# Transformer block with gated linear attention, gated MLP and feed-forward

A Trainium2 kernel in Tile, and a series of changes to it. Each change is traced through the code, then its result is given.

The kernel runs one block over 256 tokens: a layer norm, input projections, gated linear attention, a gated spatial MLP, an output projection and a gated feed-forward part. Each float32 operand of `mm3` is split into a float32r high and low part, and `mm3` adds three products in PSUM; some blocks replace plain products by products of tile sums that `sums` prepares. Weights stream through the 22 slots of tag `big` as raws and split parts, and the block functions only record steps that `start` (the first eight) and `pump` later consume in order, `pump` running the functions stored by `before` first and some of `jobs` afterwards. SP and Pool stay in program order throughout, the scalar engine does so for part of the run, and outside `start` the other engines' work may be reordered. Data dependencies are tracked per tile, so reads, writes and slot releases are ordered by generated semaphores.

## The inputs

The reference program's inputs, by name, type and shape:

~~~text
x: float32 [1, 256, 2048]
p: float32 [1, 1, 256, 256]
ln0_g: float32 [2048]
ln0_b: float32 [2048]
w_in: float32 [1, 2048, 14400]
b_in: float32 [1, 14400]
w_f2: float32 [1, 4, 16, 256]
b_f2: float32 [1, 4, 256]
gla_norm_g: float32 [1, 4, 512]
gmlp_ln_g: float32 [1, 4, 512]
gmlp_ln_b: float32 [1, 4, 512]
w_s: float32 [1, 4, 128, 128]
b_s: float32 [1, 4, 128]
w_o: float32 [1, 2048, 2048]
ln1_g: float32 [1, 2048]
ln1_b: float32 [1, 2048]
w_gu: float32 [1, 2048, 11264]
w_down: float32 [1, 5632, 2048]
w_pg: float32 [1, 2048, 2048]
b_pg: float32 [1, 2048]
w_pu: float32 [1, 256, 2048]
ln2_g: float32 [1, 2048]
ln2_b: float32 [1, 2048]
~~~

## The kernel

This version passes the check below. Parts that the changes do not touch are left out, as marked.

~~~python
from collections import deque
from contextlib import ExitStack
import concourse.bass as bass
import concourse.tile as tile
from concourse import mybir
from concourse.masks import make_identity
from concourse._compat import with_exitstack
F32 = mybir.dt.float32
F32R = mybir.dt.float32r
AF = mybir.ActivationFunctionType
ALU = mybir.AluOpType
P = 128
D = 2048
S = 256
NT = S // P
KT = D // P
CH = 64
NCH = S // CH
H = 4
DK = 256
DV = 512
R = 16
DFF = 5632
CB = 512
XC = 1024
KC = 2
S_V, S_OG, S_Z, S_U, S_GB, S_GA, S_WO, S_FF, S_DN = 0, 2, 2, 2, 2, 2, 2, 3, 2
SOON = 150
NSLOT = 22
NT2 = 7
ET = mybir.EngineType
ALPHA = 2.0 ** 0.25
EPS = 1e-5
TAU = 16.0
C_Q, C_K, C_V, C_OG, C_FG, C_U, C_Z, C_GA, C_GB = (
    0, 1024, 2048, 4096, 6144, 6208, 8256, 10304, 12352)
@with_exitstack
def block_kernel(ctx: ExitStack, tc: tile.TileContext, x, p, ln0_g, ln0_b, w_in, b_in, w_f2, b_f2,
                 gla_norm_g, gmlp_ln_g, gmlp_ln_b, w_s, b_s, w_o, ln1_g, ln1_b, w_gu, w_down,
                 w_pg, b_pg, w_pu, ln2_g, ln2_b, out):
    nc = tc.nc
    ctx.enter_context(tc.manual_schedule(engines={ET.SP, ET.Pool}))
    x, out = x[0], out[0]
    p, w_in, b_in, w_f2, b_f2 = p[0, 0], w_in[0], b_in[0], w_f2[0], b_f2[0]
    gla_g = gla_norm_g[0].rearrange("h v -> (h v)")
    gm_g = gmlp_ln_g[0].rearrange("h v -> (h v)")
    gm_b = gmlp_ln_b[0].rearrange("h v -> (h v)")
    w_s, b_s, w_o, w_gu, w_down = w_s[0], b_s[0], w_o[0], w_gu[0], w_down[0]
    w_pg, b_pg, w_pu = w_pg[0], b_pg[0], w_pu[0]
    ln1_g, ln1_b, ln2_g, ln2_b = ln1_g[0], ln1_b[0], ln2_g[0], ln2_b[0]
    const = ctx.enter_context(tc.tile_pool(name="const", bufs=1))
    big = ctx.enter_context(tc.tile_pool(name="big", bufs=NSLOT))
    tmp = ctx.enter_context(tc.tile_pool(name="tmp", bufs=4))
    sm = ctx.enter_context(tc.tile_pool(name="sm", bufs=4))
    pacc = ctx.enter_context(tc.tile_pool(name="pacc", bufs=5, space=bass.MemoryType.PSUM))
    paux = ctx.enter_context(tc.tile_pool(name="paux", bufs=3, space=bass.MemoryType.PSUM))
    def slot(name, dt=F32):
        return big.tile([P, 2048], dt, tag="big", name=name)
    def t2(name):
        return tmp.tile([P, CB], F32, tag="t2", name=name, bufs=NT2)
    def tr(name):
        return tmp.tile([P, CB], F32R, tag="t2", name=name, bufs=NT2)
    def aux(name):
        return paux.tile([P, 512], F32, tag="aux", name=name)
    def acc(name):
        return pacc.tile([P, CB], F32, tag="acc", name=name)
    class Feat:
        def __init__(self, name, per=8, lo_apart=True):
            self.name, self.per, self.tiles = name, per, {}
        def _tile(self, i):
            if i not in self.tiles:
                if self.per == 8:
                    self.tiles[i] = (slot(f"{self.name}h{i}", F32R), slot(f"{self.name}l{i}", F32R))
                else:
                    b = slot(f"{self.name}{i}", F32R)
                    self.tiles[i] = (b[:, :1024], b[:, 1024:])
            return self.tiles[i]
# ... lines 78 to 80 left out
        def group(self, k, n):
            o = (k % self.per) * S
            return tuple(x[:, o:o + n * S].rearrange("p (k s) -> p k s", s=S)
                         for x in self._tile(k // self.per))
    rows_t = {}
    def rowvec(key, src, c0, b):
        k = key, b // 2
        if k not in rows_t:
            rows_t[k] = tmp.tile([P, 2 * CB], F32, tag="bc", name=f"{key}{b // 2}", bufs=2)
            o = c0 + b // 2 * 2 * CB
            nc.sync.dma_start(rows_t[k], src[o:o + 2 * CB].partition_broadcast(P))
        return rows_t[k][:, b % 2 * CB:(b % 2 + 1) * CB]
    def row2(name, srcs, i, b):
        k = name, b // 2
        if k not in rows_t:
            rows_t[k] = slot(f"{name}r{b // 2}")
            for j, src in enumerate(srcs):
                o = b // 2 * 1024
                nc.sync.dma_start(rows_t[k][:, j * 1024:(j + 1) * 1024],
                                  src[o:o + 1024].partition_broadcast(P))
        return rows_t[k][:, i * 1024 + b % 2 * CB:i * 1024 + (b % 2 + 1) * CB]
    xs = [slot(f"xs{t}") for t in range(NT)]
    for t in range(NT):
        for c in range(D // XC):
            nc.sync.dma_start(xs[t][:, c * XC:(c + 1) * XC],
                              x[t * P:(t + 1) * P, c * XC:(c + 1) * XC])
    ident = const.tile([P, P], F32, name="ident")
    make_identity(nc, ident)
    mhalf = const.tile([P, 4], F32, name="mhalf")
    nc.vector.memset(mhalf, -0.5)
    warm = const.tile([P, 4], F32, name="warm")
    nc.scalar.activation(warm, mhalf, AF.Copy)
    ROW = {}
    cols = {}
    def load_rows(name, parts):
        rows = const.tile([P, P], F32, name=f"{name}_rows")
        nc.gpsimd.memset(rows, 0.0)
        cols[name] = const.tile([P, P], F32, name=f"{name}_cols")
        r0 = 0
        for key, src in parts:
            n = src.shape[0] // P
            eng = nc.scalar if name == "rows1" else nc.sync
            eng.dma_start(rows[r0:r0 + n, :], src.rearrange("(t q) -> t q", q=P))
            ROW[key] = (name, r0)
            r0 += n
        return rows
    ROWS1 = [("ln0g", ln0_g), ("ln0b", ln0_b)]
    ROWS2 = [("bqk", b_in[0:2048]), ("bf2", b_f2.rearrange("h d -> (h d)")), ("ln1g", ln1_g),
             ("ln1b", ln1_b), ("bs", b_s.rearrange("g i -> (g i)")), ("bfg", b_in[C_FG:C_FG + P])]
    rows1 = load_rows("rows1", ROWS1)
# ... lines 131 to 135 left out
    G = {}
# ... lines 137 to 140 left out
    pending = []
    def flush():
        while pending:
            pending.pop()()
    def run_jobs(n):
        with tc.high_priority(offset=SOON):
            while n > 0 and jobs:
                jobs.popleft()()
                n -= 1
    class Raw:
        def __init__(self):
            self.tile, self.left, self.name = None, 0, f"raw{len(halves)}"
    def add_half(raw, q, src, nk, ncol):
        halves.append((raw, q, src, nk, ncol))
        return len(halves)
    def add_step(split, use, need, free_raw=(), free_hl=None, hl=1):
        steps.append({"split": split, "use": use, "need": need, "free_raw": free_raw, "hl": hl,
                      "free_hl": 0, "out": None})
# ... lines 159 to 209 left out
    pre = {}
    def before(c, fn):
        pre.setdefault(c, []).append(fn)
    def later(n, fn):
        before(state["use"] + n, fn)
    def consume(c):
# ... lines 216 to 220 left out
    def pump(upto=None):
        end = len(steps) if upto is None else upto
        while state["use"] < end:
            c = state["use"]
            for fn in pre.pop(c, ()):
                fn()
            while True:
                if state["split"] <= c or split_ready():
                    if state["split"] < len(steps):
                        split_one()
                        while load_ready():
                            load_one()
                        continue
                break
            while load_ready():
                load_one()
            consume(c)
            run_jobs(2 if len(jobs) > 2 else 1)
    def wcols(w, c0, n=CB):
        return w[:, c0:c0 + n].rearrange("(kt p) c -> p kt c", p=P)
    def mm3(ps, xh, xl, wh, wl, start, stop, **kw):
        nc.tensor.matmul(ps, lhsT=xh, rhs=wh, start=start, stop=False, **kw)
        nc.tensor.matmul(ps, lhsT=xl, rhs=wh, start=False, stop=False, **kw)
        nc.tensor.matmul(ps, lhsT=xh, rhs=wl, start=False, stop=stop, **kw)
    def token_block(src, nk, xT, evac, name, held=None, halves=False):
        flush()
        st = {"w": {}}
        nchunk = (nk + KC - 1) // KC
        h0_, h1_ = held or (0, 0)
        def one(i, n, t, c0=0, c1=CB, ps=None):
            hi, lo = st["w"][i]
            ps = st["ps"][t] if ps is None else ps
            x = xT() if callable(xT) else xT
            for k in range(n):
                kk = i * KC + k
                xh, xl = x.at(kk, t * P, (t + 1) * P)
                mm3(ps[:, c0:c1], xh, xl, hi[:, k * CB + c0:k * CB + c1],
                    lo[:, k * CB + c0:k * CB + c1], kk == 0, kk == nk - 1)
        def size(i):
            return min(KC, nk - i * KC)
        def mk(i):
            def consume(hi, lo):
                if i == 0:
                    st["ps"] = [acc(f"{name}_{t}") for t in range(NT)]
                st["w"][i] = (hi, lo)
                keep = h0_ <= i < h1_
                final = i == nchunk - 1
                one(i, size(i), 0)
                if final:
                    if keep:
                        evac(0, st["ps"][0])
                    else:
                        jobs.append(lambda: evac(0, st["ps"][0]))
                if not keep:
                    one(i, size(i), 1)
                elif i == h1_ - 1 and halves:
                    for j in range(2):
                        ps = st["ps"][1] if j == 0 else acc(f"{name}_1b")
                        for ii in range(h0_, h1_):
                            one(ii, size(ii), 1, j * 256, (j + 1) * 256, ps)
                        evac(1, ps, half=j)
                elif i == h1_ - 1:
                    for ii in range(h0_, h1_):
                        one(ii, size(ii), 1)
                if final and not halves:
                    jobs.append(lambda: evac(1, st["ps"][1]))
            return consume
        for i in range(nchunk):
            keep = h0_ <= i < h1_
            n = add_chunk(src[:, i * KC:i * KC + size(i), :], size(i), CB, mk(i),
                          keep if keep else None)
            if keep and i == h1_ - 1:
                steps[n]["free_hl"] += h1_ - h0_
    def sums(xT, s, name):
        full = slot(f"{name}_full")
        per = xT.per
        for k in range(0, 2 * s, per):
            n = min(per, 2 * s - k)
            h, l = xT.group(k, n)
            nc.vector.tensor_tensor(out=full[:, k * S:(k + n) * S].rearrange("p (k s) -> p k s", s=S),
                                    in0=h.bitcast(F32), in1=l.bitcast(F32), op=ALU.add)
        v = full[:, :2 * s * S].rearrange("p (k o t m) -> p k o t m", o=2, t=2, m=P)
        a11, a12, a21, a22 = v[:, :, 0, 0], v[:, :, 1, 0], v[:, :, 0, 1], v[:, :, 1, 1]
        n = 4 * s * P
        f = slot(f"{name}_f")
        q = f[:, :n].rearrange("p (i k m) -> p i k m", i=4, m=P)
        nc.vector.scalar_tensor_tensor(out=q[:, 0], in0=a21, scalar=-1.0, in1=a22, op0=ALU.mult,
                                       op1=ALU.subtract)
        nc.vector.scalar_tensor_tensor(out=q[:, 1], in0=q[:, 0], scalar=-1.0, in1=a11, op0=ALU.mult,
                                       op1=ALU.subtract)
        nc.vector.tensor_tensor(out=q[:, 2], in0=a11, in1=a21, op=ALU.subtract)
        nc.vector.tensor_tensor(out=q[:, 3], in0=a12, in1=q[:, 1], op=ALU.subtract)
        if 2 * n <= 2048:
            w = slot(f"{name}_s", F32R)
            hi, lo = w[:, :n], w[:, 1024:1024 + n]
        else:
            hi, lo = slot(f"{name}_sh", F32R)[:, :n], slot(f"{name}_sl", F32R)[:, :n]
        nc.scalar.activation(hi, f[:, :n], AF.Copy)
        nc.vector.tensor_tensor(out=lo, in0=f[:, :n], in1=hi.bitcast(F32), op=ALU.subtract)
        return tuple(x.rearrange("p (i k m) -> p i k m", i=4, m=P) for x in (hi, lo))
    def pair_block(srcs, nk, xT, evacs, name, s, sT):
        npair = nk // 2
        st, B, wb = {}, {}, {}
# ... lines 324 to 390 left out
        def sc(i):
# ... lines 392 to 400 left out
            add_step(split, use, need_of[i])
        def sd(i):
            def use(w):
                mul("C12", [SX(0, i)], [W(w, 0)])
# ... lines 405 to 414 left out
        def std(i, c):
            def consume(hi, lo):
                w = [(hi[:, o * CB:(o + 1) * CB], lo[:, o * CB:(o + 1) * CB]) for o in range(2)]
                for t in range(NT):
                    mul(f"C{t + 1}{c + 1}", [X(i, 0, t), X(i, 1, t)], w)
                    done(f"C{t + 1}{c + 1}")
            add_chunk(srcs[c][:, 2 * i:2 * i + 2, :], 2, CB, consume)
        c0 = [(lambda i=i: std(i, 0)) for i in range(s, npair)]
        c1 = [(lambda i=i: std(i, 1)) for i in range(s, npair)]
        if s:
            todo = [lambda i=i: sa(i) for i in range(s)] + [flush]
            todo += [lambda i=i: sb(i) for i in range(s)]
            todo.append(c0.pop(0))
            todo += [lambda i=i: sc(i) for i in range(s)]
            todo.append(c0.pop(0))
            todo += [lambda i=i: sd(i) for i in range(s)]
            for i in range(s):
                if c0:
                    todo.append(c0.pop(0))
                todo.append(lambda i=i: se(i))
                if len(c1) > 2 or not c0:
                    todo.append(c1.pop(0))
            todo += c0 + c1
        else:
            todo = [flush] + [f for x in zip(c0, c1) for f in x]
        for f in todo[:-1]:
            f()
        pending.append(todo[-1])
    def soon(n, fn):
        before(len(steps) + n, fn)
    def pairs(w, c0, xT, evac, name, s, sT, bs=(0, 2), vecs=(), raw=None, hl=5):
        for b in bs:
            before(len(steps), lambda: limit.update(raw=raw or max(s + 2, 3), hl=hl))
            for key, src, o in vecs:
                soon(8, lambda key=key, src=src, o=o, b=b: rowvec(key, src, o, b))
            pair_block((wcols(w, c0 + b * CB), wcols(w, c0 + (b + 1) * CB)), KT, xT,
                       (evac(b), evac(b + 1)), f"{name}{b}", s, sT)
    def rstd_of(var, n, name, eps_scale=None):
        v = sm.tile([P, 4], F32, tag="rs", name=f"{name}_v", bufs=6)
        if eps_scale is None:
            nc.vector.tensor_scalar(out=v[:, :n], in0=var, scalar1=EPS, scalar2=None, op0=ALU.add)
        else:
            nc.vector.tensor_scalar(out=v[:, :n], in0=var, scalar1=eps_scale, scalar2=EPS,
                                    op0=ALU.mult, op1=ALU.add)
        r = sm.tile([P, 4], F32, tag="rs", name=f"{name}_r", bufs=6)
        nc.gpsimd.tensor_tensor(out=r[:, :n], in0=v[:, :n], in1=mhalf[:, :n], op=ALU.pow)
        return r
    def ln_stats_part(stats, j, src):
        nc.vector.bn_stats(out=stats[:, j, :], in_=src)
    def ln_finish(stats, n, name):
        mv = sm.tile([P, 2], F32, tag="mv", name=f"{name}_mv", bufs=6)
        nc.vector.bn_aggr(out=mv, in_=stats[:, :n, :])
        return mv, rstd_of(mv[:, 1:2], 1, name)
    def stats_tile(name):
        return sm.tile([P, 4, 6], F32, tag="st", name=name, bufs=6)
    def transpose4(src, name):
        ps = aux(name)
        for i in range(4):
            nc.tensor.transpose(ps[:, i * P:(i + 1) * P], src[:, i * P:(i + 1) * P], ident)
        return ps
    def split_to(src, xT, k0, t, eng=nc.vector):
        oh, ol = (x[:, :, t * P:(t + 1) * P] for x in xT.group(k0, 4))
        pv = src.rearrange("p (k s) -> p k s", s=P)
        nc.scalar.activation(oh, pv, AF.Copy)
        eng.tensor_tensor(out=ol, in0=pv, in1=oh.bitcast(F32), op=ALU.subtract)
# ... lines 480 to 485 left out
    def turn_gain(ps, key, c, name, eng):
# ... lines 487 to 490 left out
        return a
    def ln_turn(src, xT, t, c, key, name):
        ps = transpose4(src[t][:, c * CB:(c + 1) * CB], f"{name}_ps{t}_{c}")
        a = turn_gain(ps, key, c, f"{name}_{t}_{c}", nc.scalar if c == 3 else nc.vector)
        split_to(a, xT, c * 4, t)
    def pair_ps(src, k0, name):
        ps = aux(f"{name}_ps{k0}")
# ... lines 498 to 502 left out
    def pair_gain(ps, k0, key, name, eng):
        a = t2(f"{name}_{k0}")
        for i in range(2):
            sl = slice(i * S, (i + 1) * S)
            affine(eng, a[:, sl], ps[:, sl], key, k0 + i)
        return a
    def pair_split(a, xT, k0):
        xh, xl = xT.at(k0, 0, 2 * S)
        nc.scalar.activation(xh, a, AF.Copy)
        nc.vector.tensor_tensor(out=xl, in0=a, in1=xh.bitcast(F32), op=ALU.subtract)
    def ln_norm(src, dst, st, name):
        mv, r = ln_finish(st, 4, name)
        nc.vector.tensor_scalar(out=dst, in0=src, scalar1=mv[:, 0:1], scalar2=r[:, 0:1],
                                op0=ALU.subtract, op1=ALU.mult)
    def residual(g, b, c, name):
        gt, bt = (row2(name, (g, b), i, c) for i in range(2))
        for t in range(NT):
            y = h0[t][:, c * CB:(c + 1) * CB]
            nc.gpsimd.tensor_tensor(out=y, in0=y, in1=gt, op=ALU.mult)
            nc.gpsimd.tensor_tensor(out=y, in0=y, in1=bt, op=ALU.add)
    h0 = xs
    h0T = Feat("h0T")
    st0 = [stats_tile(f"st0_{t}") for t in range(NT)]
    def turn_rows(name, rows):
        ps = aux(f"{name}_ps")
        nc.tensor.transpose(ps[:, :P], rows, ident)
        nc.scalar.activation(cols[name], ps[:, :P], AF.Copy)
# ... lines 530 to 533 left out
    wsT = tuple(const.tile([P, 512], F32R, name=f"wsT{i}") for i in range(2))
    def wf_job():
        wf = G["wf"] = slot("wf")[:64, :H * DK]
        nc.gpsimd.memset(wf, 0.0)
        for h in range(H):
            nc.sync.dma_start(wf[h * R:(h + 1) * R, h * DK:(h + 1) * DK], w_f2[h])
    def ws_load():
        ws = G["ws"] = t2("ws")
        nc.sync.dma_start(ws.rearrange("p (g j) -> p g j", g=4), w_s.rearrange("g i j -> i g j"))
    def ws_job():
        ws = G["ws"]
        ps = aux("wsT_ps")
        for g in range(4):
            nc.tensor.transpose(ps[:, g * P:(g + 1) * P], ws[:, g * P:(g + 1) * P], ident)
        wt = t2("wsT")
        nc.scalar.activation(wt, ps, AF.Copy)
        nc.vector.memset(wt.rearrange("p (g i) -> p g i", g=4)[CH:P, :, 0:CH], 0.0)
        nc.scalar.activation(wsT[0], wt, AF.Copy)
        nc.vector.tensor_tensor(out=wsT[1], in0=wt, in1=wsT[0].bitcast(F32), op=ALU.subtract)
    def s0():
        return G["s0"]
    def v_evac(b):
        def evac(t, ps, add=None):
            if "v" not in G:
                G["v"] = [[slot(f"v{i}_{tt}", F32R) for tt in range(NT)] for i in range(2)]
            a = t2(f"av{b}_{t}")
            if add is not None:
                nc.vector.tensor_tensor(out=a, in0=ps, in1=add, op=ALU.add)
                ps = a
            nc.vector.tensor_tensor(out=a, in0=ps, in1=rowvec("bv", b_in, C_V, b), op=ALU.add)
            vh, vl = (x[t][:, b * CB:(b + 1) * CB] for x in G["v"])
            nc.scalar.activation(vh, a, AF.Copy)
            nc.vector.tensor_tensor(out=vl, in0=a, in1=vh.bitcast(F32), op=ALU.subtract)
        return evac
    for b in range(2):
        token_block(wcols(w_in, C_V + b * CB), KT, h0T, v_evac(b), f"v{b}", held=(0, 2) if b == 0 else None)
    if S_V:
        before(len(steps) - 8, lambda: limit.update(raw=4))
        before(len(steps) - 5, lambda: G.update(s0=sums(h0T, S_V, "sv")))
        pairs(w_in, C_V, h0T, v_evac, "v", S_V, s0, (2,), [("bv", b_in, C_V)])
        flush()
        before(len(steps), lambda: limit.update(raw=3, hl=4))
    else:
        for b in range(2, 4):
            token_block(wcols(w_in, C_V + b * CB), KT, h0T, v_evac(b), f"v{b}")
    for c in range(4):
        before(40 + 4 * c, lambda c=c: residual(ln0_g, ln0_b, c, "ln0"))
    before(10, lambda: G.update(rows2=load_rows("rows2", ROWS2)))
    before(28, lambda: turn_rows("rows2", G["rows2"]))
    before(24, wf_job)
    before(26, ws_load)
    before(36, ws_job)
    def start():
        mv, r, nb = [None] * NT, [None] * NT, [None] * NT
        def stats(t, c0, c1):
            for c in range(c0, c1):
                ln_stats_part(st0[t], c, xs[t][:, c * CB:(c + 1) * CB])
        def norm_dve(t):
            nb[t] = sm.tile([P, 1], F32, tag="nb", name=f"ln0_nb{t}")
            nc.vector.scalar_tensor_tensor(out=nb[t], in0=mv[t][:, 0:1], scalar=-1.0,
                                           in1=r[t][:, 0:1], op0=ALU.mult, op1=ALU.mult)
            nc.vector.tensor_scalar(out=h0[t][:, :1024], in0=h0[t][:, :1024], scalar1=mv[t][:, 0:1],
                                    scalar2=r[t][:, 0:1], op0=ALU.subtract, op1=ALU.mult)
        def norm_act(t):
            for c in (2, 3):
                sl = slice(c * CB, (c + 1) * CB)
                nc.scalar.activation(h0[t][:, sl], h0[t][:, sl], AF.Identity, bias=nb[t],
                                     scale=r[t][:, 0:1])
        def quad(t, c=0):
            return transpose4(h0[t][:, c * CB:(c + 1) * CB], f"h0t_ps{t}_{c}")
        ahead(4, 0)
        banks = [acc(f"init{i}") for i in range(5)]
        for j in range(4):
            for i in range(5):
                nc.tensor.matmul(banks[i][:, j * P:(j + 1) * P], lhsT=ident, rhs=ident,
                                 start=j == 0, stop=j == 3, skip_group_check=True)
        turn_rows("rows1", rows1)
        keep_busy(12, "busy1")
        stats(0, 0, 4)
        mv[0], r[0] = ln_finish(st0[0], 4, "ln0_0")
        stats(1, 0, 2)
        norm_dve(0)
        norm_act(0)
        q0 = quad(0)
        keep_busy(20, "busy2")
        stats(1, 2, 4)
        mv[1], r[1] = ln_finish(st0[1], 4, "ln0_1")
        a0 = turn_gain(q0, "ln0", 0, "h0t_0", nc.vector)
        norm_dve(1)
        ahead(4, 1)
        split_to(a0, h0T, 0, 0, nc.gpsimd)
        q1 = quad(1)
        ps = pair_ps(h0, 4, "h0t")
        a1 = turn_gain(q1, "ln0", 0, "h0t_1", nc.vector)
        ahead(4, 2)
        a = pair_gain(ps, 4, "ln0", "h0t", nc.scalar)
        split_to(a1, h0T, 0, 1, nc.gpsimd)
        pair_split(a, h0T, 4)
        consume(0)
        for c in range(1, 8):
            k0 = 2 * c + 4
            if k0 < KT:
                ps = pair_ps(h0, k0, "h0t")
            consume(c)
            if c == 1:
                norm_act(1)
            if k0 < KT:
                a = pair_gain(ps, k0, "ln0", "h0t", nc.vector if c % 2 else nc.scalar)
                ahead(c + 4, c + 2)
                pair_split(a, h0T, k0)
            else:
                ahead(c + 4, c + 3)
    with tc.manual_schedule():
        start()
    fgT = const.tile([64, S], F32, name="fgT")
# ... lines 649 to 663 left out
    def decay_logits():
# ... lines 665 to 667 left out
        for i in range(4):
# ... lines 669 to 673 left out
            for j in range(2):
                tl = 2 * i + j
                pj = ps[:, j * S:(j + 1) * S]
                nc.scalar.activation(lg[:, tl * S:(tl + 1) * S], pj, AF.Abs,
                                     bias=col("bf2", tl))
                nc.vector.tensor_scalar(out=mn[:, tl * S:(tl + 1) * S], in0=pj,
                                        scalar1=col("bf2", tl), scalar2=0.0,
                                        op0=ALU.add, op1=ALU.min)
    def decay_log(i):
        lg = G["dec"][1]
        sl = slice((i % 2) * 1024, (i % 2 + 1) * 1024)
        if i < 2:
            nc.scalar.activation(lg[:, sl], lg[:, sl], AF.Exp, scale=-1.0)
        else:
            nc.scalar.activation(lg[:, sl], lg[:, sl], AF.Ln, bias=1.0)
    def decay_scan(tl):
        mn, lg = G["dec"]
        for n in range(NCH):
            a = slice(tl * S + n * CH, tl * S + (n + 1) * CH)
            nc.vector.tensor_tensor_scan(out=mn[:, a], data0=mn[:, a], data1=lg[:, a],
                                         initial=0.0, op0=ALU.add, op1=ALU.subtract)
    def decay_ends():
        cum = G["dec"][0].rearrange("p (t n c) -> p t n c", n=NCH, c=CH)
        be = const.tile([P, 8, NCH], F32, name="be")
        nc.vector.tensor_copy(be, cum[:, :, :, CH - 1])
        es = const.tile([P, 8, NCH, NCH], F32, name="es")
        nc.vector.memset(es, 0.0)
        for m in range(NCH - 1):
            nc.vector.tensor_copy(es[:, :, m, m + 1], be[:, :, m + 1])
            for n in range(m + 2, NCH):
                nc.vector.tensor_tensor(out=es[:, :, m, n], in0=es[:, :, m, n - 1], in1=be[:, :, n],
                                        op=ALU.add)
        G["es"], G["be"] = es, be
        later(3, lambda: nc.scalar.activation(es, es, AF.Exp, scale=1.0 / TAU))
    def decay_exp(i):
        (mn, lg), be = G["dec"], G["be"]
        n = 4 * NCH
        sl = slice(i * 1024, (i + 1) * 1024)
        bev = be.rearrange("p t n -> p (t n)")[:, i * n:(i + 1) * n].unsqueeze(2).broadcast_to([P, n, CH])
        m = mn[:, sl].rearrange("p (g c) -> p g c", c=CH)
        nc.vector.tensor_tensor(out=m, in0=bev, in1=m, op=ALU.subtract)
        later(3, lambda: nc.scalar.activation(lg[:, sl], mn[:, sl], AF.Exp, scale=1.0 / TAU))
    def decay_steps():
        later(2, decay_logits)
        for i, n in enumerate((4, 5, 7, 8)):
            later(n, lambda i=i: decay_log(i))
        for i in range(8):
            later(9 + i, lambda i=i: decay_scan(i))
        later(17, decay_ends)
        for i in range(2):
            later(18 + 2 * i, lambda i=i: decay_exp(i))
    def feat_block(c0, evac, name):
        st = {}
        src = wcols(w_in, c0)
        def mk(i):
            def consume(hi, lo):
                if i == 0:
                    st["ps"] = [pacc.tile([P, CB], F32, tag="acc", name=f"{name}_{t}")
                                for t in range(2)]
                for k in range(KC):
                    kk = i * KC + k
                    for f in range(4):
                        o = k * CB + f * P
                        ps = st["ps"][f // 2][:, (f % 2) * S:(f % 2 + 1) * S]
                        mm3(ps, hi[:, o:o + P], lo[:, o:o + P], *h0T.at(kk),
                            kk == 0 and f % 2 == 0, kk == KT - 1, skip_group_check=True)
                if i == KT // KC - 1:
                    for f in range(2):
                        jobs.append(lambda f=f: evac(f, st["ps"][f]))
# ... lines 743 to 746 left out
        def evac(f, ps):
            for j in range(2):
                tl = b * 4 + f * 2 + j
                nc.scalar.activation(G["qk"][0][:, tl * S:(tl + 1) * S], ps[:, j * S:(j + 1) * S],
                                     AF.Identity, bias=col("bqk", tl))
        return evac
    def k_evac(b):
        def evac(f, ps):
            for j in range(2):
                tl = b * 4 + f * 2 + j
                nc.vector.scalar_tensor_tensor(
                    out=G["qk"][1][:, tl * S:(tl + 1) * S], in0=ps[:, j * S:(j + 1) * S],
                    scalar=col("bqk", 8 + tl),
                    in1=G["dec"][1][:, tl * S:(tl + 1) * S], op0=ALU.add, op1=ALU.mult)
            if b == 1 and f == 1:
                for h in range(H):
                    jobs.append(lambda h=h: gla_query(h))
                    jobs.append(lambda h=h: gla_scores(h))
                    jobs.append(lambda h=h: gla_out(h))
# ... lines 766 to 816 left out
    def gla_out(h):
# ... lines 818 to 822 left out
        ss = sm.tile([P, 4], F32, tag="ss", name=f"ss{h}")
        pso = []
        for t in range(NT):
            po = aux(f"o_ps{h}_{t}")
            for j in range(t + 1):
                ts = slice(t * P, (t + 1) * P)
                mm3(po, sh[:, j, ts], sl[:, j, ts], vh[j][:, hs], vl[j][:, hs], j == 0, j == t)
            junk = t2(f"sq{h}_{t}")
            nc.scalar.activation(junk, po, AF.Square, accum_out=ss[:, t:t + 1])
            pso.append(po)
        r = rstd_of(ss[:, :NT], NT, f"glan{h}", eps_scale=1.0 / DV)
        for t in range(NT):
            nc.vector.scalar_tensor_tensor(out=ya[t][:, hs], in0=pso[t], scalar=r[:, t:t + 1],
                                           in1=gbc, op0=ALU.mult, op1=ALU.mult)
    def biased(t, ps, key, src, c0, b, add=None):
        a = t2(f"a_{key}{b}_{t}")
        if add is not None:
            nc.vector.tensor_tensor(out=a, in0=ps, in1=add, op=ALU.add)
            ps = a
        nc.vector.tensor_tensor(out=a, in0=ps, in1=rowvec(f"b_{key}", src, c0, b), op=ALU.add)
        return a
    def og_evac(b):
        def evac(t, ps, add=None):
            a = biased(t, ps, "og", b_in, C_OG, b, add)
            nc.scalar.activation(a, a, AF.Silu)
            y = G["ya"][t][:, b * CB:(b + 1) * CB]
            nc.vector.tensor_tensor(out=y, in0=y, in1=a, op=ALU.mult)
        return evac
    soon(4, lambda: rowvec("b_og", b_in, C_OG, 0))
    for b in range(2):
        token_block(wcols(w_in, C_OG + b * CB), KT, h0T, og_evac(b), f"og{b}")
    n_act = len(steps) - 2
    before(len(steps) - 3, lambda: G.update(s0=sums(h0T, max(S_OG, S_U, S_GB), "s0")))
    pairs(w_in, C_OG, h0T, og_evac, "og", S_OG, s0, (2,), [("b_og", b_in, C_OG)])
    def gm_row(i, b):
        return row2("gm", (gm_g, gm_b), i, b)
    def z_evac(b):
        def evac(t, ps, add=None):
            if b == 0 and t == 0:
                G["yb"] = [slot(f"yb{t}") for t in range(NT)]
            a = biased(t, ps, "z", b_in, C_Z, b, add)
            nc.scalar.activation(a, a, AF.Gelu)
            st = stats_tile(f"zst{b}_{t}")
            nc.vector.bn_stats(out=st[:, 0, :], in_=a)
            mv, r = ln_finish(st, 1, f"zln{b}_{t}")
            nc.vector.scalar_tensor_tensor(out=a, in0=a, scalar=mv[:, 0:1],
                                           in1=gm_row(0, b), op0=ALU.subtract,
                                           op1=ALU.mult)
            nc.vector.scalar_tensor_tensor(out=a, in0=a, scalar=r[:, 0:1],
                                           in1=gm_row(1, b), op0=ALU.mult, op1=ALU.add)
            w = []
            def parts():
                ah, al = tr(f"zh{b}_{t}"), tr(f"zl{b}_{t}")
                nc.scalar.activation(ah, a, AF.Copy)
                nc.vector.tensor_tensor(out=al, in0=a, in1=ah.bitcast(F32), op=ALU.subtract)
                w.extend((ah, al))
            def mix():
                ah, al = w
                po = aux(f"sg{b}_{t}")
                gs = slice(b * P, (b + 1) * P)
                mm3(po, wsT[0][:, gs], wsT[1][:, gs], ah, al, True, True)
                nc.scalar.activation(G["yb"][t][:, b * CB:(b + 1) * CB], po, AF.Identity,
                                     bias=col("bs", b))
            later(7, parts)
            later(11, mix)
        return evac
    soon(8, lambda: gm_row(0, 0))
    pairs(w_in, C_Z, h0T, z_evac, "z", S_Z, s0, (0,), [("b_z", b_in, C_Z)])
    soon(8, lambda: gm_row(0, 2))
    pairs(w_in, C_Z, h0T, z_evac, "z", 0, s0, (2,), [("b_z", b_in, C_Z)])
    def yb_evac(key, c0, b, fn):
        def evac(t, ps, add=None):
            a = biased(t, ps, key, b_in, c0, b, add)
            nc.scalar.activation(a, a, fn)
            y = G["yb"][t][:, b * CB:(b + 1) * CB]
            nc.vector.tensor_tensor(out=y, in0=y, in1=a, op=ALU.mult)
        return evac
    pairs(w_in, C_U, h0T, lambda b: yb_evac("u", C_U, b, AF.Gelu), "u", 0, s0, (0,), [("b_u", b_in, C_U)])
    pairs(w_in, C_U, h0T, lambda b: yb_evac("u", C_U, b, AF.Gelu), "u", S_U, s0, (2,),
          [("b_u", b_in, C_U)])
    pairs(w_in, C_GB, h0T, lambda b: yb_evac("gb", C_GB, b, AF.Sigmoid), "gb", S_GB, s0, (0, 2), [("b_gb", b_in, C_GB)])
    def ga_evac(b):
        def evac(t, ps, add=None):
            if "mT" not in G:
                G["mT"] = Feat("mT")
            a = biased(t, ps, "ga", b_in, C_GA, b, add)
            nc.scalar.activation(a, a, AF.Sigmoid)
            cs = slice(b * CB, (b + 1) * CB)
            nc.vector.tensor_tensor(out=a, in0=a, in1=G["ya"][t][:, cs], op=ALU.mult)
            nc.vector.tensor_tensor(out=a, in0=a, in1=G["yb"][t][:, cs], op=ALU.add)
            def tr():
                split_to(transpose4(a, f"mtp{b}_{t}"), G["mT"], b * 4, t)
            jobs.append(tr)
        return evac
    pairs(w_in, C_GA, h0T, ga_evac, "ga", S_GA, s0, (0,), [("b_ga", b_in, C_GA)], 3, 4)
    soon(2, lambda: rowvec("b_ga", b_in, C_GA, 2))
    for b in range(2, 4):
        token_block(wcols(w_in, C_GA + b * CB), KT, h0T, ga_evac(b), f"ga{b}")
    st1 = [stats_tile(f"st1_{t}") for t in range(NT)]
    def wo_evac(b):
        def evac(t, ps, add=None):
            r = h0[t][:, b * CB:(b + 1) * CB]
            nc.vector.scalar_tensor_tensor(out=r, in0=r, scalar=ALPHA, in1=ps, op0=ALU.mult, op1=ALU.add)
            if add is not None:
                nc.vector.tensor_tensor(out=r, in0=r, in1=add, op=ALU.add)
            ln_stats_part(st1[t], b, r)
            if b == 3:
                ln_norm(h0[t], h0[t], st1[t], f"ln1_{t}")
        return evac
    before(len(steps) - 5, lambda: G.update(sm=sums(G["mT"], S_WO, "sm")))
    pairs(w_o, 0, lambda: G["mT"], wo_evac, "wo", S_WO, lambda: G["sm"], (0,))
    flush()
    before(len(steps), lambda: limit.update(raw=3, hl=4))
    for b in range(2, 4):
        token_block(wcols(w_o, b * CB), KT, lambda: G["mT"], wo_evac(b), f"wo{b}",
                    held=(4, 8) if b == 3 else None)
    class PT:
        def __init__(self, x):
            self.x = x
        def at(self, k, a=0, b=S):
            return tuple(x[:, k * S + a:k * S + b] for x in self.x)
    def p_job():
        pT = tr("pT0"), tr("pT1")
        G["pT"] = PT(pT)
        pin = t2("pin").rearrange("p (t c) -> p t c", t=NT)
        nc.sync.dma_start(pin, p.rearrange("(t q) c -> q t c", q=P))
        ps = aux("pT_ps")
        for k in range(2):
# ... lines 951 to 954 left out
        nc.vector.tensor_tensor(out=pT[1], in0=ps, in1=pT[0].bitcast(F32), op=ALU.subtract)
    before(len(steps) - 16, p_job)
    def pu_evac(b):
        def evac(t, ps):
            if "pu" not in G:
                G["pu"] = [slot(f"pu{t}") for t in range(NT)]
            nc.scalar.activation(G["pu"][t][:, b * CB:(b + 1) * CB], ps, AF.Copy)
        return evac
# ... lines 963 to 966 left out
    def h1T_get():
        return h1T["x"]
# ... lines 969 to 979 left out
        def evac(t, ps, add=None):
            cs = slice(b * CB, (b + 1) * CB)
            a = biased(t, ps, "pg", b_pg, 0, b, add)
            nc.scalar.activation(a, a, AF.Sigmoid)
            nc.vector.tensor_tensor(out=a, in0=a, in1=G["pu"][t][:, cs], op=ALU.mult)
            nc.vector.scalar_tensor_tensor(out=r1[t][:, cs], in0=r1[t][:, cs], scalar=ALPHA, in1=a,
                                           op0=ALU.mult, op1=ALU.add)
        return evac
    silu_t = {}
    def gate_evac(j):
        def evac(t, ps, add=None):
            a = t2(f"gt{j}_{t}")
            if add is not None:
                nc.vector.tensor_tensor(out=a, in0=ps, in1=add, op=ALU.add)
                ps = a
            nc.scalar.activation(a, ps, AF.Silu)
            silu_t[(j, t)] = a
        return evac
    def up_evac(j, part, k0):
        def evac(t, ps, add=None):
            if ("act", part) not in G:
                G["act", part] = Feat(f"act{part}_", 4)
            act = G["act", part]
            a = silu_t.pop((j, t))
            if add is not None:
                u = t2(f"up{j}_{t}")
                nc.vector.tensor_tensor(out=u, in0=ps, in1=add, op=ALU.add)
                ps = u
            nc.vector.tensor_tensor(out=a, in0=a, in1=ps, op=ALU.mult)
            def tr():
                split_to(transpose4(a, f"atp{j}_{t}"), act, k0, t)
            jobs.append(tr)
        return evac
    st2 = [sm.tile([P, 8, 6], F32, tag="st8", name=f"st2_{t}", bufs=2) for t in range(NT)]
# ... lines 1014 to 1017 left out
    def ln2_out(t):
# ... lines 1019 to 1021 left out
        nb = sm.tile([P, 1], F32, tag="nb", name=f"ln2_nb{t}")
        nc.vector.scalar_tensor_tensor(out=nb, in0=mv[:, 0:1], scalar=-1.0, in1=r[:, 0:1],
                                       op0=ALU.mult, op1=ALU.mult)
        for c in (3, 0, 1, 2):
# ... lines 1026 to 1035 left out
            if c != 3:
                nc.sync.dma_start(out[t * P:(t + 1) * P, sl], y[:, sl])
        nc.sync.dma_start(out[t * P:(t + 1) * P, 3 * CB:], y[:, 3 * CB:])
    def down_evac(b, last):
        def evac(t, ps, add=None, half=None):
            c0, c1 = (0, CB) if half is None else (half * 256, (half + 1) * 256)
            r = r1[t][:, b * CB:(b + 1) * CB]
            nc.vector.tensor_tensor(out=r[:, c0:c1], in0=r[:, c0:c1], in1=ps[:, c0:c1], op=ALU.add)
            if add is not None:
                nc.vector.tensor_tensor(out=r, in0=r, in1=add, op=ALU.add)
            if last:
                for c in range(c0, c1, 256):
                    nc.vector.bn_stats(out=st2[t][:, (b * CB + c) // 256, :], in_=r[:, c:c + 256])
                if b == 3 and c1 == CB:
                    ln2_out(t)
        return evac
    for c in range(4):
        soon(5 + 3 * c, lambda c=c: residual(ln1_g, ln1_b, c, "ln1"))
    soon(3, lambda: rowvec("b_pg", b_pg, 0, 0))
    for b in range(4):
        if b == 2:
            soon(3, lambda: rowvec("b_pg", b_pg, 0, 2))
        token_block(wcols(w_pg, b * CB), KT, h1T_get, pg_evac(b), f"pg{b}",
                    held=(0, 4) if b == 0 else None)
    before(len(steps) - 8, lambda: G.update(s1=sums(h1T["x"], S_FF, "s1")))
    j = 0
    for part, npair in enumerate((3, 3, 3, 2)):
        k_first = j * 4
        before(len(steps), lambda: limit.update(raw=S_FF + 2, hl=5))
        for i in range(npair):
            pair_block((wcols(w_gu, j * CB), wcols(w_gu, DFF + j * CB)), KT, h1T_get,
                       (gate_evac(j), up_evac(j, part, i * 4)), f"gu{j}", S_FF, s1)
            j += 1
        before(len(steps) + (2 * S_DN + 1 + (npair - 2) * 2 if S_DN else (npair - 1) * 2),
               lambda: run_jobs(100))
        src = [w_down[k_first * P:(k_first + npair * 4) * P, b * CB:(b + 1) * CB].rearrange(
            "(kt p) c -> p kt c", p=P) for b in range(4)]
        act = lambda part=part: G["act", part]
        if S_DN:
            before(len(steps) - 6, lambda part=part: G.update(sd=sums(G["act", part], S_DN, f"sd{part}")))
            before(len(steps), lambda: limit.update(raw=4, hl=5))
        for b in (0, 2):
            if S_DN and (part < 3 or b == 0):
                pair_block(src[b:b + 2], npair * 4, act,
                           (down_evac(b, part == 3), down_evac(b + 1, part == 3)),
                           f"dn{part}_{b}", S_DN, lambda: G["sd"])
        if part < 3 and S_DN:
            continue
        for b in range(2 if S_DN else 0, 4):
            last = part == 3 and b == 3
            if last:
                before(len(steps) - 6, load_gb2)
            token_block(src[b], npair * 4, act, down_evac(b, part == 3),
                        f"dn{part}_{b}", held=(0, 4) if last else None, halves=last)
    pump(8)
    with tc.manual_schedule(engines={ET.Activation}):
        pump(n_act)
    pump()
    run_jobs(100)
_INS = ["x", "p", "ln0_g", "ln0_b", "w_in", "b_in", "w_f2", "b_f2", "gla_norm_g", "gmlp_ln_g",
        "gmlp_ln_b", "w_s", "b_s", "w_o", "ln1_g", "ln1_b", "w_gu", "w_down", "w_pg", "b_pg",
        "w_pu", "ln2_g", "ln2_b"]
_OUTS = [((1, 256, 2048), "float32")]
def kernel(**inputs):
# ... lines 1100 to 1106 left out
    for name in _INS:
        a = _np.ascontiguousarray(inputs[name])
        arrays[f"in_{name}_dram"] = a
        args.append(nc.dram_tensor(f"in_{name}_dram", a.shape, _mybir.dt.from_np(a.dtype),
                                   kind="ExternalInput").ap())
    for i, (shape, dtype) in enumerate(_OUTS):
        dt = _mybir.dt.from_np(_np.dtype(dtype))
        args.append(nc.dram_tensor(f"out_{i}_dram", shape, dt, kind="ExternalOutput").ap())
# ... lines 1115 to 1120 left out
~~~

## The check

Each version is built for the chip and then run in the instruction-level simulator with its race detector on. The run must end, and the outputs must be finite and agree with the reference within bounds. A version can fail by a data race (a PSUM bank conflict among them), a semaphore race, a deadlock, NaN or inf, wrong values, a read of memory that it has not written, or a refusal by the build. The simulator fills memory that was never written with NaN and refuses most reads of bytes that still belong to an earlier tile. Tile gives a tile its slot at its first write; tiles of one tag take their slots in the order in which the code first writes them, while other ready work may be reordered; a deadlock over slots is found when the kernel is built.

## Change 1, to the kernel above

This one passes the check and is taken as given; some later changes start from it.

~~~diff
--- before.py
+++ after.py
@@ -24,7 +24,7 @@
 CB = 512
 XC = 1024
 KC = 2
-S_V, S_OG, S_Z, S_U, S_GB, S_GA, S_WO, S_FF, S_DN = 0, 2, 2, 2, 2, 2, 2, 3, 2
+S_V, S_OG, S_Z, S_U, S_GB, S_GA, S_WO, S_FF, S_DN = 2, 3, 2, 3, 3, 2, 2, 3, 2
 SOON = 150
 NSLOT = 22
 NT2 = 7
@@ -537,11 +537,9 @@
         nc.gpsimd.memset(wf, 0.0)
         for h in range(H):
             nc.sync.dma_start(wf[h * R:(h + 1) * R, h * DK:(h + 1) * DK], w_f2[h])
-    def ws_load():
-        ws = G["ws"] = t2("ws")
+    def ws_job():
+        ws = t2("ws")
         nc.sync.dma_start(ws.rearrange("p (g j) -> p g j", g=4), w_s.rearrange("g i j -> i g j"))
-    def ws_job():
-        ws = G["ws"]
         ps = aux("wsT_ps")
         for g in range(4):
             nc.tensor.transpose(ps[:, g * P:(g + 1) * P], ws[:, g * P:(g + 1) * P], ident)
@@ -577,12 +575,11 @@
         for b in range(2, 4):
             token_block(wcols(w_in, C_V + b * CB), KT, h0T, v_evac(b), f"v{b}")
     for c in range(4):
-        before(40 + 4 * c, lambda c=c: residual(ln0_g, ln0_b, c, "ln0"))
+        before(62 + 5 * c, lambda c=c: residual(ln0_g, ln0_b, c, "ln0"))
     before(10, lambda: G.update(rows2=load_rows("rows2", ROWS2)))
-    before(28, lambda: turn_rows("rows2", G["rows2"]))
-    before(24, wf_job)
-    before(26, ws_load)
-    before(36, ws_job)
+    before(14, lambda: turn_rows("rows2", G["rows2"]))
+    before(14, wf_job)
+    before(26, ws_job)
     def start():
         mv, r, nb = [None] * NT, [None] * NT, [None] * NT
         def stats(t, c0, c1):
~~~

## Change 2, to the kernel above

~~~diff
--- before.py
+++ after.py
@@ -712,7 +712,7 @@
         bev = be.rearrange("p t n -> p (t n)")[:, i * n:(i + 1) * n].unsqueeze(2).broadcast_to([P, n, CH])
         m = mn[:, sl].rearrange("p (g c) -> p g c", c=CH)
         nc.vector.tensor_tensor(out=m, in0=bev, in1=m, op=ALU.subtract)
-        later(3, lambda: nc.scalar.activation(lg[:, sl], mn[:, sl], AF.Exp, scale=1.0 / TAU))
+        nc.scalar.activation(lg[:, sl], mn[:, sl], AF.Exp, scale=1.0 / TAU)
     def decay_steps():
         later(2, decay_logits)
         for i, n in enumerate((4, 5, 7, 8)):
@@ -848,6 +848,8 @@
             y = G["ya"][t][:, b * CB:(b + 1) * CB]
             nc.vector.tensor_tensor(out=y, in0=y, in1=a, op=ALU.mult)
         return evac
+    def s0():
+        return G["s0"]
     soon(4, lambda: rowvec("b_og", b_in, C_OG, 0))
     for b in range(2):
         token_block(wcols(w_in, C_OG + b * CB), KT, h0T, og_evac(b), f"og{b}")
~~~

The change issues the exponential in `decay_exp` at once instead of three steps later, and defines `s0` a second time. Two things are to be checked: whether every `decay_scan` read of `lg` precedes its overwrite and no circular wait arises in the scalar engine's program order, and whether each `pairs` call still obtains the intended `G["s0"]` through the second `s0`.

`decay_steps` puts `decay_scan(0)` to `decay_scan(7)` at offsets 9 to 16, `decay_ends` at 17 and `decay_exp` at 18 and 20. Each scan reads 256 columns of `lg`. `decay_exp(0)` overwrites columns 0 to 1023, read by scans 0 to 3, and `decay_exp(1)` the columns of scans 4 to 7. All eight reads stand in the code before either overwrite, so the tracked write-after-read edges hold the exponential back.

The exponential reads `mn[:, sl]`, written by the vector subtract just above it. That subtract needs `be` and the scans, and the scans need the `AF.Ln` results of offsets 7 and 8, which precede the exponential in scalar program order. The subtract needs nothing that stands behind the exponential, so no circle closes.

Both bodies of `s0` are `return G["s0"]`, looked up when called. `S_V` is 0, so the branch that passes the first function is not taken. The remaining write of that key is `G.update(s0=sums(h0T, max(S_OG, S_U, S_GB), "s0"))`, three steps before the `og` pair. Every later call of `s0` obtains those sums; the `wo` pair reads `G["sm"]` instead.

Verdict: it passes the check.

Result: the version passed the check.

## Change 3, on top of change 1

~~~diff
--- before.py
+++ after.py
@@ -24,7 +24,7 @@
 CB = 512
 XC = 1024
 KC = 2
-S_V, S_OG, S_Z, S_U, S_GB, S_GA, S_WO, S_FF, S_DN = 2, 3, 2, 3, 3, 2, 2, 3, 2
+S_V, S_IN, S_U0, S_GA, S_WO, S_PG, S_FF, S_DN = 2, 2, 0, 2, 2, 0, 3, 1
 SOON = 150
 NSLOT = 22
 NT2 = 7
@@ -442,9 +442,8 @@
         pending.append(todo[-1])
     def soon(n, fn):
         before(len(steps) + n, fn)
-    def pairs(w, c0, xT, evac, name, s, sT, bs=(0, 2), vecs=(), raw=None, hl=5):
+    def pairs(w, c0, xT, evac, name, s, sT, bs=(0, 2), vecs=()):
         for b in bs:
-            before(len(steps), lambda: limit.update(raw=raw or max(s + 2, 3), hl=hl))
             for key, src, o in vecs:
                 soon(8, lambda key=key, src=src, o=o, b=b: rowvec(key, src, o, b))
             pair_block((wcols(w, c0 + b * CB), wcols(w, c0 + (b + 1) * CB)), KT, xT,
@@ -515,7 +514,7 @@
         nc.vector.tensor_scalar(out=dst, in0=src, scalar1=mv[:, 0:1], scalar2=r[:, 0:1],
                                 op0=ALU.subtract, op1=ALU.mult)
     def residual(g, b, c, name):
-        gt, bt = (row2(name, (g, b), i, c) for i in range(2))
+        gt, bt = rowvec(f"{name}g", g, 0, c), rowvec(f"{name}b", b, 0, c)
         for t in range(NT):
             y = h0[t][:, c * CB:(c + 1) * CB]
             nc.gpsimd.tensor_tensor(out=y, in0=y, in1=gt, op=ALU.mult)
@@ -566,8 +565,8 @@
     for b in range(2):
         token_block(wcols(w_in, C_V + b * CB), KT, h0T, v_evac(b), f"v{b}", held=(0, 2) if b == 0 else None)
     if S_V:
-        before(len(steps) - 8, lambda: limit.update(raw=4))
-        before(len(steps) - 5, lambda: G.update(s0=sums(h0T, S_V, "sv")))
+        before(len(steps) - 4, lambda: G.update(s0=sums(h0T, S_V, "sv")))
+        before(len(steps), lambda: limit.update(raw=4, hl=5))
         pairs(w_in, C_V, h0T, v_evac, "v", S_V, s0, (2,), [("bv", b_in, C_V)])
         flush()
         before(len(steps), lambda: limit.update(raw=3, hl=4))
@@ -575,7 +574,7 @@
         for b in range(2, 4):
             token_block(wcols(w_in, C_V + b * CB), KT, h0T, v_evac(b), f"v{b}")
     for c in range(4):
-        before(62 + 5 * c, lambda c=c: residual(ln0_g, ln0_b, c, "ln0"))
+        before(30 + 5 * c, lambda c=c: residual(ln0_g, ln0_b, c, "ln0"))
     before(10, lambda: G.update(rows2=load_rows("rows2", ROWS2)))
     before(14, lambda: turn_rows("rows2", G["rows2"]))
     before(14, wf_job)
@@ -849,8 +848,9 @@
     for b in range(2):
         token_block(wcols(w_in, C_OG + b * CB), KT, h0T, og_evac(b), f"og{b}")
     n_act = len(steps) - 2
-    before(len(steps) - 3, lambda: G.update(s0=sums(h0T, max(S_OG, S_U, S_GB), "s0")))
-    pairs(w_in, C_OG, h0T, og_evac, "og", S_OG, s0, (2,), [("b_og", b_in, C_OG)])
+    before(len(steps) - 3, lambda: G.update(s0=sums(h0T, S_IN, "s0")))
+    before(len(steps), lambda: limit.update(raw=4, hl=5))
+    pairs(w_in, C_OG, h0T, og_evac, "og", S_IN, s0, (2,), [("b_og", b_in, C_OG)])
     def gm_row(i, b):
         return row2("gm", (gm_g, gm_b), i, b)
     def z_evac(b):
@@ -884,7 +884,7 @@
             later(11, mix)
         return evac
     soon(8, lambda: gm_row(0, 0))
-    pairs(w_in, C_Z, h0T, z_evac, "z", S_Z, s0, (0,), [("b_z", b_in, C_Z)])
+    pairs(w_in, C_Z, h0T, z_evac, "z", 0, s0, (0,), [("b_z", b_in, C_Z)])
     soon(8, lambda: gm_row(0, 2))
     pairs(w_in, C_Z, h0T, z_evac, "z", 0, s0, (2,), [("b_z", b_in, C_Z)])
     def yb_evac(key, c0, b, fn):
@@ -894,10 +894,10 @@
             y = G["yb"][t][:, b * CB:(b + 1) * CB]
             nc.vector.tensor_tensor(out=y, in0=y, in1=a, op=ALU.mult)
         return evac
-    pairs(w_in, C_U, h0T, lambda b: yb_evac("u", C_U, b, AF.Gelu), "u", 0, s0, (0,), [("b_u", b_in, C_U)])
-    pairs(w_in, C_U, h0T, lambda b: yb_evac("u", C_U, b, AF.Gelu), "u", S_U, s0, (2,),
+    pairs(w_in, C_U, h0T, lambda b: yb_evac("u", C_U, b, AF.Gelu), "u", S_U0, s0, (0,), [("b_u", b_in, C_U)])
+    pairs(w_in, C_U, h0T, lambda b: yb_evac("u", C_U, b, AF.Gelu), "u", S_IN, s0, (2,),
           [("b_u", b_in, C_U)])
-    pairs(w_in, C_GB, h0T, lambda b: yb_evac("gb", C_GB, b, AF.Sigmoid), "gb", S_GB, s0, (0, 2), [("b_gb", b_in, C_GB)])
+    pairs(w_in, C_GB, h0T, lambda b: yb_evac("gb", C_GB, b, AF.Sigmoid), "gb", S_IN, s0, (0, 2), [("b_gb", b_in, C_GB)])
     def ga_evac(b):
         def evac(t, ps, add=None):
             if "mT" not in G:
@@ -911,7 +911,8 @@
                 split_to(transpose4(a, f"mtp{b}_{t}"), G["mT"], b * 4, t)
             jobs.append(tr)
         return evac
-    pairs(w_in, C_GA, h0T, ga_evac, "ga", S_GA, s0, (0,), [("b_ga", b_in, C_GA)], 3, 4)
+    before(len(steps), lambda: limit.update(raw=3, hl=4))
+    pairs(w_in, C_GA, h0T, ga_evac, "ga", S_GA, s0, (0,), [("b_ga", b_in, C_GA)])
     soon(2, lambda: rowvec("b_ga", b_in, C_GA, 2))
     for b in range(2, 4):
         token_block(wcols(w_in, C_GA + b * CB), KT, h0T, ga_evac(b), f"ga{b}")
@@ -927,6 +928,7 @@
                 ln_norm(h0[t], h0[t], st1[t], f"ln1_{t}")
         return evac
     before(len(steps) - 5, lambda: G.update(sm=sums(G["mT"], S_WO, "sm")))
+    before(len(steps), lambda: limit.update(raw=4, hl=5))
     pairs(w_o, 0, lambda: G["mT"], wo_evac, "wo", S_WO, lambda: G["sm"], (0,))
     flush()
     before(len(steps), lambda: limit.update(raw=3, hl=4))
@@ -1063,8 +1065,7 @@
             pair_block((wcols(w_gu, j * CB), wcols(w_gu, DFF + j * CB)), KT, h1T_get,
                        (gate_evac(j), up_evac(j, part, i * 4)), f"gu{j}", S_FF, s1)
             j += 1
-        before(len(steps) + (2 * S_DN + 1 + (npair - 2) * 2 if S_DN else (npair - 1) * 2),
-               lambda: run_jobs(100))
+        before(len(steps) + (npair - 1) * 2, lambda: run_jobs(100))
         src = [w_down[k_first * P:(k_first + npair * 4) * P, b * CB:(b + 1) * CB].rearrange(
             "(kt p) c -> p kt c", p=P) for b in range(4)]
         act = lambda part=part: G["act", part]
~~~

The change renames and lowers several S counts, sets limits outside `pairs`, moves `residual` earlier and reads its rows through `rowvec`, and moves `run_jobs(100)`. Two things are to be checked: whether the two `bc` buffers can serve the `residual` rows and the bias rows in their order of first writes without a circular wait, and whether `G["act", part]` is written before the `dn` steps read it.

`rowvec` gives each key and pair of blocks a tile of tag `bc`, with `bufs=2`. The first two V blocks, steps 0 to 15, use `bv0`, and `soon(8, ...)` writes `bv1` at step 24. At step 30 `residual` writes `ln0g0`, which takes the slot `bv0` left, and then needs a third live row, `ln0b0`.

Pool is in program order, and the Trainium skill's page "PSUM — Partial Sum Buffer" calls its queue strict FIFO. The t=1 multiply and the multiplies of step 35, the later readers of `ln0g0`, stand behind the t=0 add, which needs `ln0b0`. `bv1` waits for `v_evac(2)` and `v_evac(3)`, at the end of the pair's 22 `todo` entries besides `flush`, steps 16 to 37 at one step each. `pump` issues the splits of steps 34 to 37 after step 30's functions, with SP stopped at the `ln0b0` DMA and Pool at the add; at step 31 it also issues the load of a later raw, which stands behind that DMA on SP, and the split tiles of steps 36 and 37 are first written after that raw in the order of tag `big`. Both slots stay held, so the wait is circular.

`G["act", part]` is in order: from L = `len(steps)`, the last `gu` chunk is L+1, `run_jobs(100)` falls at L+2 or L+4, and the last tile is first read from L+5 on.

Verdict: it deadlocks.

Result: the version deadlocked.

~~~text
DeadlockException: Deadlock detected!
Tile ln0b0_822 (needed by I-823, InstDMACopy from kernel.py::91) is waiting for a slot of tag 'bc' of pool 'tmp' (bufs=2); all of that tag's slots are held by bv1_723, ln0g0_820.
If the tiles on a line above must be live at the same time, raise bufs= for their tag or give some of them another tag.
  line 1113, in kernel: with _tile.TileContext(nc) as tc:
~~~

## Change 4, on top of change 1

~~~diff
--- before.py
+++ after.py
@@ -563,19 +563,10 @@
             nc.scalar.activation(vh, a, AF.Copy)
             nc.vector.tensor_tensor(out=vl, in0=a, in1=vh.bitcast(F32), op=ALU.subtract)
         return evac
-    for b in range(2):
+    for b in range(4):
         token_block(wcols(w_in, C_V + b * CB), KT, h0T, v_evac(b), f"v{b}", held=(0, 2) if b == 0 else None)
-    if S_V:
-        before(len(steps) - 8, lambda: limit.update(raw=4))
-        before(len(steps) - 5, lambda: G.update(s0=sums(h0T, S_V, "sv")))
-        pairs(w_in, C_V, h0T, v_evac, "v", S_V, s0, (2,), [("bv", b_in, C_V)])
-        flush()
-        before(len(steps), lambda: limit.update(raw=3, hl=4))
-    else:
-        for b in range(2, 4):
-            token_block(wcols(w_in, C_V + b * CB), KT, h0T, v_evac(b), f"v{b}")
     for c in range(4):
-        before(62 + 5 * c, lambda c=c: residual(ln0_g, ln0_b, c, "ln0"))
+        before(30 + 5 * c, lambda c=c: residual(ln0_g, ln0_b, c, "ln0"))
     before(10, lambda: G.update(rows2=load_rows("rows2", ROWS2)))
     before(14, lambda: turn_rows("rows2", G["rows2"]))
     before(14, wf_job)
@@ -700,8 +691,8 @@
             for n in range(m + 2, NCH):
                 nc.vector.tensor_tensor(out=es[:, :, m, n], in0=es[:, :, m, n - 1], in1=be[:, :, n],
                                         op=ALU.add)
+        nc.scalar.activation(es, es, AF.Exp, scale=1.0 / TAU)
         G["es"], G["be"] = es, be
-        later(3, lambda: nc.scalar.activation(es, es, AF.Exp, scale=1.0 / TAU))
     def decay_exp(i):
         (mn, lg), be = G["dec"], G["be"]
         n = 4 * NCH
~~~

The change computes all four V blocks with `token_block`, moves `residual` to steps 30 through 45, and issues the exponential of `es` inside `decay_ends`. Two things are to be checked: whether the `big` slots for the `ln0` rows at the new steps are released without a circular wait, and whether the exponential of `es` follows all vector writes of `es` without blocking the scalar engine's program order.

Four `token_block` calls of eight chunks make V steps 0 to 31, and no `sums` tile lives there any more. At step 30 `xs` holds 2 slots of `big`, `h0T` 4, `G["v"]` 4 and `wf` 1; `ln0r0` is the twelfth of 22, leaving ten for weights. `row2` puts gain and bias into one tile, so the Pool operations of one `residual` call need no second slot. `ln0r0` is last read at step 35, and `ln0r1` follows at step 40; counting `G["dec"]` and `G["qk"]` at two slots each, that makes 16. The split weights in the other slots are released by matmuls on `h0T` and the raws by their splits, none of which need an `ln0` row. As data, the rows' own readers need only their DMA and `h0`.

In `decay_ends` the vector engine writes `es` by the memset, the copies and the adds, all above the activation. Tracked edges make the exponential follow them. Those writes read only `be` and `es`; `be` comes from the scans, which need the `AF.Ln` results issued earlier on the scalar engine. The exponential therefore waits in program order for nothing behind it, and it leaves `be` untouched.

Verdict: it passes the check.

Result: the version passed the check.
